# A change to a kernel

A Trainium2 kernel in raw Bass. Each change is traced through the code before it is run; then its result is given, and at the end why.

## The inputs

From the reference program:

~~~python
D_MODEL = 1024
BATCH = 1
SEQ = 512
DEPTH = 1
CHUNK = 64
Q_BLOCK = 128
EPS = 1e-6
NEG_INF = -1e30
N_ATTN_HEADS = 8
HEAD_DIM = D_MODEL // (2 * N_ATTN_HEADS)
V_HEAD_DIM = 2 * HEAD_DIM
QK_WIDTH = N_ATTN_HEADS * 2 * HEAD_DIM
ATTN_WIDTH = N_ATTN_HEADS * V_HEAD_DIM
D_RNN = (5 * D_MODEL) // 4
RNN_BLOCK = 64
N_RNN_BLOCKS = D_RNN // RNN_BLOCK
CONV_WIDTH = 4
RG_C = 8.0
N_BRANCH = 2
IN_SPLITS = (QK_WIDTH, 2 * QK_WIDTH, 2 * QK_WIDTH + ATTN_WIDTH,
             2 * QK_WIDTH + ATTN_WIDTH + D_RNN, 2 * QK_WIDTH + ATTN_WIDTH + 2 * D_RNN)
IN_COLS = 2 * QK_WIDTH + ATTN_WIDTH + 2 * D_RNN + N_BRANCH * D_MODEL
PEER_HEADS = 8
PEER_N_KEYS = 128
PEER_N_EXPERTS = PEER_N_KEYS ** 2
PEER_QDIM = 256
PEER_HALF = PEER_QDIM // 2
PEER_TOPK = 16
PEER_BLOCK = 128
MEM_LEN = 256
HEAD_DIM_2 = 64
ATTN_WIDTH_2 = D_MODEL // 2
N_Q_HEADS = ATTN_WIDTH_2 // HEAD_DIM_2
N_KV_HEADS = N_Q_HEADS // 4
Q_PER_KV = N_Q_HEADS // N_KV_HEADS
WINDOW = 128
BLOCK = 128
def setup_inputs(seed=0):
    out = dict(first_inputs(seed))
    for name, value in second_inputs(seed + 1).items():
        if name != "x":
            out[name + "_2"] = value
    return out
def setup_inputs(seed=0):
    import zlib
    import numpy as np
    out = dict(_drawn_inputs(seed))
    spreads = {}
    factors = {'b_gate': 4.836,
     'q_norm_g': 3.118,
     'k_norm_g': 2.879,
     'lambda_k2': 5.692,
     'subln_g': 2.781,
     'b_rg_a': 8.0,
     'b_rg_x': 8.0,
     'g_ffn1_2': 2.948,
     'g_mix_2': 3.229,
     'g_q_2': 8.0,
     'g_k_2': 8.0,
     'sinks_2': 200.0,
     'b_dw_2': 17.972,
     'g_conv_ln_2': 17.658,
     'b_conv_ln_2': 44.163,
     'g_mem_2': 8.0,
     'g_mq_2': 8.0,
     'g_mk_2': 8.0,
     'g_ffn2_2': 3.291}
    for name, (base, spread) in spreads.items():
        noise = np.random.default_rng([zlib.crc32(name.encode()), seed]).standard_normal(out[name].shape)
        drawn = base * np.exp(spread * noise) if base else spread * noise
        out[name] = jnp.asarray(drawn.astype(out[name].dtype))
    for name, factor in factors.items():
        out[name] = (out[name] * factor).astype(out[name].dtype)
    return out
~~~

## The kernel

This version passes the check below. Parts that the changes do not touch are left out, as marked.

~~~python
from contextlib import ExitStack
import concourse.bass as bass
from concourse import mybir
F32 = mybir.dt.float32
F32R = mybir.dt.float32r
BF16 = mybir.dt.bfloat16
U32 = mybir.dt.uint32
I32 = mybir.dt.int32
ALU = mybir.AluOpType
ACT = mybir.ActivationFunctionType
# ... lines 11 to 16 stand in the diff
INV_FREQ = [1.0, 0.1939227432012558, 0.03760603070259094, 0.007292664609849453,
            0.0014142135623842478, 0.00027424818836152554, 5.3182957344688475e-05,
            1.0313385246263351e-05]
PCOLS = {}
def _cols():
    at = 0
# ... lines 23 to 55 left out
    for step in peer_order():
# ... lines 57 to 63 left out
        for half in range(2):
# ... lines 65 to 78 left out
class Signal:
    def __init__(self, sem, step=1):
        self.sem, self.step, self.n, self.at = sem, step, 0, {}
    def up(self, *names):
        self.n += self.step
        for name in names:
            self.at[name] = self.n
        return self.sem
class Blank:
    def then_inc(self, sem, n):
        return self
# ... lines 90 to 95 left out
class Waits:
    def __init__(self, eng, units):
        self.eng, self.seen, self.units, self.j = eng, {}, units, 0
    def wait_ge(self, signal, name):
        counting = not self.eng
        v = name if isinstance(name, int) else signal.at.get(name, 0) if counting else signal.at[name]
        if v > self.seen.get(id(signal), 0) and not counting:
            self.seen[id(signal)] = v
            self.eng.wait_ge(signal.sem, v)
# ... lines 105 to 109 left out
def f(ap):
    return ap.bitcast(F32)
# ... lines 112 to 149 left out
        for _ in range(n):
# ... lines 151 to 174 left out
    for _ in side:
# ... lines 176 to 180 left out
def peer_order():
    out, s = [], 0
    def u(n):
        nonlocal s
        for _ in range(min(n, 1024 - s)):
            out.append(("u", s))
            s += 1
# ... lines 188 to 191 left out
    for n, step in enumerate((("top", 0, 0), ("top", 0, 1), ("cand", 0), ("best", 0), ("pick", 0, 0), ("pick", 0, 1), ("share", 0))):
        out.append(step + ((0, 2),))
        u((4, 4, 8, 8, 4, 4, 8)[n])
    for h in range(8):
# ... lines 196 to 203 left out
        for c, step in enumerate(("cand", "best")):
# ... lines 205 to 207 left out
            u(8 if h else 8 * c)
        for c in range(2):
# ... lines 210 to 231 stand in the diff
def mixer_unit(step, late=False):
    what, at = step[0], 1 if late else 0
    if what in ("v2", "u0", "ug0"):
        return "w_in2", {"v2": 5, "u0": 6, "ug0": 8}[what], 1024
    if what == "proj" and step[2] == at:
        x = step[1]
        return "w_in2", {"u1": 7, "ug1": 9}[x] if x in ("u1", "ug1") else IN2[x[1]], 1024
    if what == "taps" and step[2] == at:
# ... lines 240 to 245 left out
    bank = {("q", 0): (1, None), ("qs", 0): (1, ("q", 0)), ("qt", 0): (1, ("qs", 0))}
    before = {0: "kt", 1: ("qt", 0), 4: "ug0"}
# ... lines 248 to 255 left out
        bank[x] = (b, before[b])
        before[b] = x
# ... lines 258 to 365 left out
        step = next(taps, None)
# ... lines 367 to 390 left out
        for row in late:
# ... lines 392 to 401 left out
    for step in taps:
        out.append(step)
    for row in late:
        out.append(("low", row))
    for g in (side, beside):
        for _ in g:
            pass
    return out, bank
def build(nc, a, out):
    with ExitStack() as ctx:
        signals = []
        def signal(name, step=1):
            signals.append(Signal(ctx.enter_context(nc.semaphore(name)), step))
            return signals[-1]
        base = 16512
        pos = [base]
        def at(name, cols, dt, offset=None, size=4):
            off = pos[0] if offset is None else offset
            t = nc.alloc_sbuf_tensor_at(name, [128, cols], dt, offset=off)
            if offset is None:
                pos[0] += (cols * size + 31) // 32 * 32
            return t, off
        NRAW, NW = 5, 5
        raw_t, _ = at("raw", NRAW * 1024, F32)
        whl_t, _ = at("whl", NW * 2048, F32R)
        X_t, _ = at("X", 4096, F32)
        H_t, h_off = at("H", 8192, F32R)
        GA_t, _ = at("GA", 8192, F32, offset=h_off)
        S_t, s_off = at("S", 16384, F32R)
        ST_t, _ = at("ST", 16384, F32, offset=s_off)
        scr_t, scr_off = at("scr", 10 * 512, F32)
# ... lines 433 to 439 stand in the diff
        idb_t, _ = at("idb", 128, BF16, size=2)
        m2b_t, _ = at("m2b", 256, BF16, size=2)
        m1b_t, _ = at("m1b", 64, BF16, size=2)
        sm_t, _ = at("sm", 256, F32)
        su_t, _ = at("su", 256, U32)
        assert pos[0] <= nc.sbuf_usable_end
        pb = ctx.enter_context(nc.psum_tensor("pb", [128, 4096], F32))
        bank = [pb[:, 512 * i:512 * i + 512] for i in range(8)]
        gd = nc.dram_tensor("gd", [128, 128, 512], F32).ap()
        ad = nc.dram_tensor("ad", [128, 128, 512], F32).ap()
# ... lines 450 to 454 left out
        ident, ones, blk, iota = cst(C_ID, 128), cst(C_ONE, 128), cst(C_BLK, 128), cst(C_IOTA, 128)
        perm, invf, eps, eps2, hpi = cst(C_PERM, 128), cst(C_INVF, 1), cst(C_EPS, 1), cst(C_EPS2, 1), cst(C_HPI, 1)
        def cut(ap, n, w=512):
# ... lines 458 to 463 stand in the diff
        units = unit_order()
        unit_at = {u[:2]: j for j, u in enumerate(units)}
# ... lines 466 to 475 left out
        prod, act, dve, pool = signal("pe_products"), signal("act_results"), signal("dve_results"), signal("pool_results")
        w_hi, w_lo = signal("weight_high_parts"), signal("weight_low_parts")
        w_in = [signal(f"weights_landed{i}", 16) for i in range(NRAW)]
        x_in = [signal(f"x_landed{i}", 16) for i in range(4)]
        cst_in, prm_in, lam_in = signal("constants_landed", 16), signal("parameters_landed", 16), signal("lambdas_landed", 16)
        pos_in, mem_in = signal("positions_landed", 16), [signal(f"memory_landed{i}", 16) for i in range(4)]
        gate_out = [signal(f"gate_stored{i}", 16) for i in range(3)]
        gate_in = [signal(f"gate_landed{i}", 16) for i in range(4)]
# ... lines 484 to 493 stand in the diff
        rhf, rlf = cut(ST_t, 10), cut(ST_t[:, 5120:10240], 10)
# ... lines 495 to 514 left out
        posu, pt = su_t[:, 128:192], su_t[:, 192:256]
        I1, I2, TS = scr[0], scr[1], scr[2]
# ... lines 517 to 532 stand in the diff
        g_clear = gd.rearrange("i p t -> (i p t)").rearrange("(z p f) -> z p f", z=32, p=128)
        def share_of(h):
            return ST_t[:, 3264 + 64 * (h % 2):3328 + 64 * (h % 2)]
        def ga(p):
            o = (ST_t[:, 8192:16384] if p < 4 else GA_t)[:, 2048 * (p % 4):2048 * (p % 4) + 2048]
            return o[:, 0:2 * TD], o[:, 1024:1024 + 2 * TD]
# ... lines 539 to 588 left out
        def tensor(eng, e):
# ... lines 590 to 594 left out
            def linear(j, o, hh, hl, ready, done, ks=range(8), kk=8, n=T, start=True, stop=True):
                q.wait_ge(w_lo, j + 1)
                for k in ks:
                    q.wait_ge(dve, ready[k])
                    c = slice(128 * k, 128 * k + 128)
                    last = triple(o[:, 0:n], whi(j)[:, c], wlo(j)[:, c], hh[k], hl[k],
                                  start and k == 0, stop and k == kk - 1)
                if k == kk - 1:
                    last.then_inc(prod.up(("w", j), done), 1)
# ... lines 604 to 808 left out
            def experts():
                q.wait_ge(act, ("o_sq", 7))
                h2 = [("h", "2", k) for k in range(8)]
                ju = None
                for step in choice:
                    what = step[0]
                    if what == "u":
                        i, k = step[1] // 8, step[1] % 8
                        if k == 0:
                            ju = q.unit("pu", i)
                            if i > 1:
# ... lines 820 to 826 stand in the diff
                        j = q.unit("w_pq", n)
                        if n == 0:
# ... lines 829 to 835 left out
                    elif what == "sk":
# ... lines 837 to 844 left out
                        for b in range(4):
                            t = slice(128 * b, 128 * b + 128)
                            last = triple(bank[sk_bank[c]][:, t], qh[c][:, t], ql[c][:, t], whi(j), wlo(j), True, True)
# ... lines 848 to 857 stand in the diff
                        if k % 4 == 0 and n > 3:
                            q.wait_ge(act, ("put", n - 4))
# ... lines 860 to 864 left out
                for g in range(16):
                    w = wac[g % 2]
                    for half in range(2):
                        for p in range(4):
# ... lines 869 to 871 left out
                            for i in range(2):
                                for d in range(4):
                                    m = 4 * half + d
                                    if p == 0 and i == 0:
                                        if g:
# ... lines 877 to 884 stand in the diff
                                    if (g, p, i) == (15, 3, 1):
                                        q.wait_ge(dve, ("tail", 63))
                                        last = e.matmul(bank[m][:, TD:T], tail_sum[:, 128 * m:128 * m + 128], sel, start=True,
# ... lines 888 to 927 left out
            def mixer():
# ... lines 929 to 946 left out
                for step in mixing:
# ... lines 948 to 1038 left out
                    elif what == "scores":
                        n = step[1]
                        i, qb = n // 4, n % 4
                        first, _, key = mix_from(n)
# ... lines 1043 to 1071 left out
                    elif what == "values":
                        n = step[1]
                        first, _, key = mix_from(n)
# ... lines 1075 to 1099 left out
        def scalar(eng, e):
# ... lines 1101 to 1108 left out
            def run(func, o, x, own=False, **kw):
                table(func, own)
                return e.activation(o, x, func, **kw)
            def copy(o, x):
                return e.activation(o, x, ACT.Copy)
# ... lines 1114 to 1228 left out
            def first_attention():
                for step in attention:
# ... lines 1231 to 1239 left out
                    elif what == "k1":
# ... lines 1241 to 1244 left out
                        run(ACT.Square, qkf[i][2], bank[1]).then_inc(act.up(("k_sq", h)), 1)
# ... lines 1246 to 1293 left out
                    elif what == "values" and step[1] % 4 == 3:
# ... lines 1295 to 1297 left out
                        run(ACT.Square, ohf[h], obank).then_inc(act.up(("o_sq", h)), 1)
# ... lines 1299 to 1303 left out
            def merge():
                for m in range(8):
                    s = scr[m % 4]
                    q.wait_ge(gate_in[m % 4], ("gate", 8 + m))
                    run(ACT.Sigmoid, s, s, bias=prm("b_gate", m)).then_inc(act.up(("agate", m)), 1)
# ... lines 1309 to 1317 left out
            def experts():
                norm("2", scr, scr[8], bank[7], Hh, lambda: split(unit_at["w_pq", 0] + NW - 1))
                for step in choice:
                    what = step[0]
                    if what == "u":
                        i, k = step[1] // 8, step[1] % 8
                        if k == 0:
                            weights("pu", i)
                        if k == 7:
# ... lines 1327 to 1333 stand in the diff
                        if n == 0:
                            weights("w_pq", 0)
# ... lines 1336 to 1344 left out
                        weights("w_pq", n)
                    elif what == "sk":
# ... lines 1347 to 1356 stand in the diff
                        q.wait_ge(dve, ("shifted", h, b0))
                        run(ACT.Exp, soft, soft).then_inc(act.up(("shares", h, b0)), 1)
                acts(0)
                for g in range(16):
# ... lines 1361 to 1366 stand in the diff
                                gained("3", p, ("pv", 15, p), "g_ffn1_2", Hh)
                for k in range(4, 8):
                    gained("3", k, ("pv", 15, k), "g_ffn1_2", Hh)
            def acts(g, ps=range(4)):
                for p in ps:
# ... lines 1372 to 1377 left out
                    copy(wac[g % 2][0][:, 1024 * p:1024 * p + 2 * TD], ga(n)[1]).then_inc(act.up(("wact_hi", n)), 1)
            def ffn(tag):
                f_ = "1" if tag == "3" else "2"
                beside = before_mixer() if tag == "3" else iter(())
                for gi in range(4):
                    for i in range(FG[gi][0], sum(FG[gi])) if gi < 3 else ():
# ... lines 1384 to 1389 left out
                        run(ACT.Silu, s, s).then_inc(act.up(("silu", tag, i)), 1)
# ... lines 1391 to 1401 left out
            def before_mixer():
                q.wait_ge(dve, "angle")
                cs, sn = cos_t[:, 0:512], cos_t[:, 512:1024]
                run(ACT.Sin, sn, scr[1]).then_inc(act.up("sin"), 1)
                q.wait_ge(dve, "abs_angle")
                run(ACT.Sin, cs, scr[3], scale=-1.0, bias=hpi).then_inc(act.up("cos"), 1)
# ... lines 1408 to 1411 left out
            def mixer():
# ... lines 1413 to 1417 left out
                for c in range(2):
                    q.wait_ge(prod, ("mem", c))
                    copy(mklf[c], bank[2 + c][:, 0:256])
                    run(ACT.Square, mkhf[c], bank[2 + c][:, 0:256]).then_inc(act.up(("mk_sq", c)), 1)
# ... lines 1422 to 1426 left out
                for step in mixing:
# ... lines 1428 to 1433 left out
                    if what == "kraw":
                        q.wait_ge(prod, "k2")
                        copy(klf, bank[0])
                        run(ACT.Square, khf, bank[0]).then_inc(act.up("k2_sq"), 1)
# ... lines 1438 to 1448 left out
                    elif what == "glu0":
                        q.wait_ge(prod, ("ug2", 0))
                        q.wait_ge(dve, "k2_scaled")
                        run(ACT.Sigmoid, scr[7], bank[4]).then_inc(act.up(("sig", 0)), 1)
# ... lines 1453 to 1461 left out
                    elif what == "qraw":
# ... lines 1463 to 1468 left out
                        run(ACT.Square, qdf[i % 2][0], b).then_inc(act.up(("mq_sq", i)), 1)
# ... lines 1470 to 1487 left out
                    elif what == "craw":
                        q.wait_ge(prod, ("taps", 3))
                        run(ACT.Identity, ylf[5], bank[5], bias=prm("b_dw_2", 1)).then_inc(act.up("c_raw"), 1)
                    elif what == "ccentre":
                        for c in range(2):
                            q.wait_ge(dve, ("c_centre", c))
                            run(ACT.Square, yhf[4 + c], ylf[4 + c]).then_inc(act.up(("c_sq", c)), 1)
                    elif what == "csum2":
                        root(("c_ln", "c_r"), bank[mixbank["cs2"][0]], scr[6], 256, "csum2")
                    elif what == "cscale":
                        for c in range(2):
                            q.wait_ge(dve, ("c_scaled", c))
                            run(ACT.Silu, ylf[4 + c], ylf[4 + c], bias=prm("b_conv_ln_2", c)).then_inc(act.up(("c_silu", c)), 1)
# ... lines 1501 to 1503 left out
                    elif what == "soft":
                        n = step[1]
                        first, end, _ = mix_from(n)
# ... lines 1507 to 1521 left out
                    elif what == "mixed":
                        n = step[1]
                        row, t, o = mix_row(n), slice(128 * (n % 4), 128 * (n % 4) + 128), 256 * (n % 2)
                        q.wait_ge(prod, ("mvalues", n))
                        copy(ylf[row][0:64, t], obank[0:64, o:o + 128])
                        copy(ylf[row][64:128, t], obank[64:128, o + 128:o + 256]).then_inc(act.up(("mixed", n)), 1)
                        if n % 4 == 3:
                            q.wait_ge(act, ("mixed", n))
                            copy(yh[row], ylf[row]).then_inc(act.up(("y_hi", row)), 1)
# ... lines 1531 to 1542 left out
        def vector(eng, e):
            q, lo_done = Waits(eng, units), [0]
            def then(inst, *names):
                inst.then_inc(dve.up(*names), 1)
                q.wait_ge(dve, dve.n)
            def tt(o, x, y, op):
                return e.tensor_tensor(o, x, y, op)
            def ts(o, x, s1, op0, s2=None, op1=None):
# ... lines 1551 to 1558 stand in the diff
                    q.wait_ge(w_hi, j + 1)
                    tt(wlo(j), raw(j), f(whi(j)), ALU.subtract).then_inc(w_lo.up(), 1)
# ... lines 1561 to 1563 left out
            def gained(tag, k, gain, hi, lo, done):
                q.wait_ge(act, ("ghi", tag, k))
                stt(lo[k], X[k], prm(gain, k), f(hi[k]), ALU.mult, ALU.subtract).then_inc(dve.up(done), 1)
            def norm(tag, xs, gains, sq, r, hi, lo, mid=lambda: None):
                mid()
                for k in range(9):
                    if k < 8:
                        q.wait_ge(act, ("rstd", tag))
                        stt(sq[k], xs[k], gains[k], r, ALU.mult, ALU.mult).then_inc(dve.up(("scaled", tag, k)), 1)
# ... lines 1573 to 1577 left out
            def scalars():
# ... lines 1579 to 1583 left out
                e.tensor_reduce(sm_t[:, 1:2], sm_t[:, 192:256], AX_X, ALU.add).then_inc(dve.up("lambda_sums"), 1)
# ... lines 1585 to 1602 left out
            def conv4(c, beside=()):
# ... lines 1604 to 1614 left out
                stt(cv, pad[i][:, 29:541], w[0], cv, ALU.mult, ALU.add).then_inc(dve.up(("conv", c)), 1)
# ... lines 1616 to 1618 left out
            def rnn_gates(pair):
# ... lines 1620 to 1625 left out
                for c in pair:
                    m = scr[3 * (c % 2) + 2]
                    q.wait_ge(act, ("decay2", c))
                    stt(m, rhf[c], 1.0, m, ALU.add, ALU.mult).then_inc(dve.up(("mult2", c)), 1)
# ... lines 1630 to 1776 left out
            def experts():
                norm("2", X, gains("norm2_g"), scr, scr[8], Hh, Hl)
                q.wait_ge(prod, ("out", 7))
                for step in choice:
# ... lines 1781 to 1822 left out
                    elif what == "best":
# ... lines 1824 to 1828 left out
                        tt(soft, top, top[:, :, 0:1].to_broadcast([128, b1 - b0, 16]), ALU.subtract).then_inc(
# ... lines 1830 to 1843 left out
                    elif what == "share":
                        h, (b0, b1) = step[1:]
                        top, soft = TSv[:, b0:b1, h, :], share_of(h).rearrange("p (b k) -> p b k", b=4)[:, b0:b1]
                        total, at_ = sm_t[:, b0:b1], ST[:, 3392:3456].rearrange("p (b k) -> p b k", b=4)[:, b0:b1]
                        then(stt(at_, I1v[:, b0:b1, h, :], 128.0, I2v[:, b0:b1, h, :], ALU.mult, ALU.add))
                        then(stt(at_, at_, 512.0, tok[:, b0:b1], ALU.mult, ALU.add))
                        then(e.tensor_copy(place[:, b0:b1, h, :], at_))
                        q.wait_ge(act, ("shares", h, b0))
                        then(e.tensor_reduce(total, soft, AX_X, ALU.add))
# ... lines 1853 to 1864 stand in the diff
                            q.wait_ge(tail_in, "lists")
                            ts(expert, picks, 9, ALU.logical_shift_right).then_inc(dve.up("experts"), 1)
# ... lines 1867 to 1869 left out
                        tt(o1.rearrange("p (u i) -> p u i", u=4), iota.unsqueeze(1).to_broadcast([128, 4, 128]),
                           I1t[:, 4 * n:4 * n + 4].unsqueeze(2).to_broadcast([128, 4, 128]), ALU.is_equal)
# ... lines 1872 to 1875 left out
                acts(0)
                for g in range(16):
                    for half in range(2):
                        for p in range(4):
                            weights("pv", (2 * g + half) * 4 + p)
                            if half == 0 and g < 15:
# ... lines 1882 to 1888 stand in the diff
                            tt(X[m][:, t], X[m][:, t], bank[m][:, t], ALU.add).then_inc(dve.up(("pv", g, m)), 1)
# ... lines 1890 to 1899 stand in the diff
                    q.wait_ge(row_in[j % 4], ("row", j))
                    if j == 0:
                        ts(tail_sum, tail_row[0], w, ALU.mult).then_inc(dve.up(("tail", 0)), 1)
                    else:
                        q.wait_ge(dve, ("tail", j - 1))
                        stt(tail_sum, tail_row[j % 4], w, tail_sum, ALU.mult, ALU.add).then_inc(dve.up(("tail", j)), 1)
            def acts(g, ps=range(4)):
                for p in ps:
                    n = 4 * g + p
                    x, y = ga(n)
                    if n < 4:
                        q.wait_ge(gd_in[n], ("gd", n))
# ... lines 1912 to 1916 left out
            def ffn(tag):
                f_ = "1" if tag == "3" else "2"
                beside = before_mixer() if tag == "3" else iter(())
                for gi in range(4):
# ... lines 1921 to 1934 left out
                    if gi:
                        for m in range(8):
                            weights("wd" + f_, (gi - 1) * 8 + m)
                            q.wait_ge(prod, ("down", tag, gi, m))
                            stt(X[m], bank[down_bank(gi, m)], 0.5, X[m], ALU.mult, ALU.add).then_inc(
# ... lines 1940 to 1944 left out
            def before_mixer():
# ... lines 1946 to 1957 left out
                stt(r, ang, -1.0, ang, ALU.mult, ALU.max).then_inc(dve.up("abs_angle"), 1)
# ... lines 1959 to 1961 left out
            def mixer():
# ... lines 1963 to 1965 left out
                def sink(i):
                    e.tensor_copy(both[:, :, 256:257], prm("sinks_2", 2 * i, 2).unsqueeze(2)).then_inc(dve.up(("sink", i)), 1)
# ... lines 1968 to 1971 left out
                for step in mixing:
# ... lines 1973 to 1978 left out
                    if what == "kscale":
                        q.wait_ge(act, "k2_r")
                        stt(klf, klf, prm("g_k_2"), scr[7], ALU.mult, ALU.mult).then_inc(dve.up("k2_scaled"), 1)
# ... lines 1982 to 2032 left out
                    elif what == "cj":
                        j = step[1]
                        q.wait_ge(dve, ("cv", j - 1) if j else "c0")
                        stt(ylf[4], pad[0][:, 2 + j:514 + j], wd2[0][j], ylf[4], ALU.mult, ALU.add).then_inc(
                            dve.up(("cv", j)), 1)
                    elif what == "ccentre":
                        q.wait_ge(prod, "csum1")
                        for c in range(2):
                            stt(ylf[4 + c], bank[mixbank["cs1"][0]], -1.0 / 256, ylf[4 + c], ALU.mult, ALU.add).then_inc(
                                dve.up(("c_centre", c)), 1)
                    elif what == "cscale":
                        q.wait_ge(act, "c_r")
                        for c in range(2):
                            stt(ylf[4 + c], ylf[4 + c], prm("g_conv_ln_2", c), scr[6], ALU.mult, ALU.mult).then_inc(
# ... lines 2047 to 2051 left out
                    elif what == "soft":
                        n = step[1]
                        first, end, _ = mix_from(n)
# ... lines 2055 to 2059 left out
                    elif what == "weigh":
# ... lines 2061 to 2069 left out
                        tt(wide(weighed[n % 2])[:, :, k:256], exps[n % 2][:, :, k:256],
                           rc.unsqueeze(2).to_broadcast([128, 2, 256 - k]), ALU.mult).then_inc(dve.up(("mweigh", n)), 1)
# ... lines 2072 to 2077 left out
                    elif what == "low":
                        row = step[1] if step[1] < 4 else step[1] + 2
                        q.wait_ge(act, ("y_hi", row))
                        tt(yl[row], ylf[row], f(yh[row]), ALU.subtract).then_inc(dve.up(("y", row)), 1)
                for m in range(8):
# ... lines 2083 to 2085 left out
                    tt(X[m], X[m], bank[out_bank[m][0]], ALU.add).then_inc(dve.up(("x", "4", m)), 1)
# ... lines 2087 to 2090 left out
            def by_position(x, s, b, turned, sin_done, done, before=None):
# ... lines 2092 to 2094 left out
                tt(s, b, cos_t[:, 512:1024], ALU.mult).then_inc(dve.up(sin_done), 1)
                tt(x, x, cos_t[:, 0:512], ALU.mult).then_inc(dve.up(), 1)
                q.wait_ge(dve, dve.n)
                tt(x, x, s, ALU.add).then_inc(dve.up(done), 1)
# ... lines 2099 to 2105 left out
        def gpsimd(eng, e):
            q = Waits(eng, units)
            def squares(tag, xs, ready):
                for k, x in enumerate(xs):
# ... lines 2110 to 2112 left out
                    if k:
                        q.wait_ge(pool, pool.n)
                        e.tensor_tensor(sum_sq, sum_sq, one_sq, ALU.add).then_inc(
                            pool.up(*([("sq", tag)] if k == len(xs) - 1 else [])), 1)
            q.wait_ge(cst_in, "cst")
# ... lines 2118 to 2153 stand in the diff
            squares("3", X, lambda k: (dve, ("pv", 15, k)))
            q.wait_ge(prod, ("sums", "3"))
# ... lines 2156 to 2159 left out
        def sync(eng, e):
# ... lines 2161 to 2239 left out
                for m in range(8):
                    weights("w_out", m)
# ... lines 2242 to 2251 stand in the diff
                for i in (2 * p, 2 * p + 1):
                    q.wait_ge(spilled[i % 3], ("act", i))
                for o, d in ((x, gd), (y, ad)) if p > 3 else ((y, ad),):
                    e.dma_start(o.rearrange("p (i t) -> p i t", i=2), dense(d, p)).then_inc(ga_in[p % 4].up(("ga", p)), 16)
            def experts():
                for step in choice:
                    what = step[0]
                    if what == "u":
                        i, k = step[1] // 8, step[1] % 8
                        if k == 0:
# ... lines 2262 to 2286 stand in the diff
                for p in range(4):
                    load_ga(4 + p)
                for g in range(16):
                    for half in range(2):
                        for p in range(4):
                            weights("pv", (2 * g + half) * 4 + p)
                            if half == 0 and g < 14:
                                load_ga(4 * (g + 2) + p)
            def ffn(tag):
                f_ = "1" if tag == "3" else "2"
                for gi in range(4):
# ... lines 2298 to 2300 left out
                    if gi:
                        for m in range(8):
                            weights("wd" + f_, (gi - 1) * 8 + m)
                            if tag == "3" and gi == 2 and m == 0:
                                q.wait_ge(dve, ("h", "3", 7))
                                e.dma_start(scr[0].bitcast(I32), a["pos"]).then_inc(pos_in.up("positions"), 16)
# ... lines 2307 to 2341 left out
        def _(eng):
            sync(eng, eng)
        @block.scalar
        def _(eng):
            scalar(eng, eng)
        @block.vector
        def _(eng):
            vector(eng, eng)
        @block.gpsimd
        def _(eng):
            gpsimd(eng, eng)
        @block.tensor
        def _(eng):
            tensor(eng, eng)
def _layout(inputs):
# ... lines 2357 to 2387 left out
    d["sk"] = np.ascontiguousarray(z["peer_sub_keys"][0].reshape(16, 128, 128).transpose(0, 2, 1))
    d["pu"] = np.ascontiguousarray(
# ... lines 2390 to 2396 stand in the diff
        wd = tiles(z[f"w_{nm}_down_2"][0])
        full = np.zeros((24, 128, 1024), f32)
# ... lines 2399 to 2459 left out
~~~

## The check

Each version is built for the chip and then run in the instruction-level simulator with its race detector on. The run must end, and the outputs must be finite and agree with the reference within bounds. A version can fail by a data race, a semaphore race, a deadlock, NaN or inf, wrong values, a read of memory that it has not written, or a refusal by the build. The simulator fills memory that was never written with NaN and refuses most reads of bytes that still belong to an earlier tile.

## Change 1, to the kernel above

~~~diff
--- before.py
+++ after.py
@@ -11,6 +11,7 @@
 AX_X = mybir.AxisListType.X
 T = 512
 TD = 448
+UROWS = 16
 D = 1024
 EPS = 1e-6
 LAM_INIT = 0.2
@@ -210,22 +211,28 @@
             out.append(("pick", h, c, bs))
             u(8 if h else 8 * c)
         out.append(("share", h, bs))
-        u(24 if h == 7 else 8 if h else 0)
+        u(24 if h == 7 else 16 if h else 0)
     out.append(("over",))
     u(8)
     for q in range(3):
         out.append(("rows", q))
-    for q in range(16):
-        if q + 3 < 16:
+    out.append(("turn_x",))
+    for q in range(32):
+        if q + 3 < 32:
             out.append(("rows", q + 3))
         for k in range(4 * q, 4 * q + 4):
             out.append(("g", k))
             if k % 4 == 3 and q:
                 out.append(("put", q - 1))
-            u(3)
-    out.append(("put", 15))
-    u(64)
+            u(2)
+        if q == 16:
+            u(24)
+    out.append(("put", 31))
+    u(32)
     out.append(("ga",))
+    for j in range(UROWS):
+        u(8 * (127 - UROWS + j) - s)
+        out.append(("dot", j))
     u(1024)
     return out
 IN2 = (0, 1, 2, 3, 10, 11)
@@ -433,7 +440,7 @@
         scr_r, _ = at("scr_r", 10 * 512, F32R, offset=scr_off)
         pad_t, pad_off = at("pad", 2 * 544, F32)
         pad_r, _ = at("pad_r", 2 * 544, F32R, offset=pad_off)
-        place_t, _ = at("place", 512, I32, offset=pad_off)
+        place_t, _ = at("place", 576, I32, offset=pad_off)
         cst_t, _ = at("cst", NC_, F32)
         prm_t, _ = at("prm", NP, F32)
         cos_t, _ = at("rope", 1024, F32)
@@ -458,6 +465,7 @@
             return [ap[:, w * k:w * k + w] for k in range(n)]
         X = cut(X_t, 8)
         Hh, Hl = cut(H_t, 8), cut(H_t[:, 4096:8192], 8)
+        Hdh, Hdl = [x[:, 0:TD] for x in Hh], [x[:, 0:TD] for x in Hl]
         scr = cut(scr_t, 10)
         pad = cut(pad_t, 2, 544)
         ST = ST_t[:, :]
@@ -484,10 +492,11 @@
         spilled = [signal(f"acts_stored{i}", 16) for i in range(3)]
         zeroed = signal("table_of_weights_cleared", 16)
         put_in = [signal(f"shares_added{i}", 16) for i in range(3)]
-        tail_in, picked = signal("last_tokens_lists_landed", 16), [signal(f"last_tokens_acts_landed{i}", 16) for i in range(2)]
+        tail_in, half_in = signal("last_tokens_lists_landed", 16), signal("half_block_lists_landed", 16)
+        urow_in = [signal(f"rows_of_first_table_landed{i}", 16) for i in range(4)]
         row_in = [signal(f"rows_of_second_table_landed{i}", 16) for i in range(4)]
         gd_in = [signal(f"first_weights_landed{i}", 16) for i in range(4)]
-        g_out = [signal(f"shares_stored{i}", 16) for i in range(2)]
+        g_out = signal("shares_stored", 16)
         ga_in = [signal(f"acts_and_weights_landed{i}", 16) for i in range(4)]
         x_out = signal("result_stored", 16)
         rh, rl = cut(S_t, 10), cut(S_t[:, 5120:10240], 10)
@@ -517,16 +526,20 @@
         I1v, I2v, TSv = (z.rearrange("p (b h k) -> p b h k", b=4, h=8) for z in (I1, I2, TS))
         pq_bank, sk_bank = (2, 6), (3, 7)
         tok = cst(C_TOK, 4).unsqueeze(2).to_broadcast([128, 4, 16])
-        place = place_t[:, :].rearrange("p (b h k) -> p b h k", b=4, h=8)
+        place = place_t[:, 0:512].rearrange("p (b h k) -> p b h k", b=4, h=8)
         over = ST[:, 3456:3840]
         I1t, I2t, TSt = cut(over, 3, 128)
         share_t, act_t, sel, tail_w = (sm_t[:, 64 * i:64 * i + 64] for i in range(4))
         picks, expert = su_t[:, 0:64], su_t[:, 64:128]
-        place_u = place_t[:, :].bitcast(U32).rearrange("p (b h k) -> p b h k", b=4, h=8)
+        place_u = place_t[:, 0:512].bitcast(U32).rearrange("p (b h k) -> p b h k", b=4, h=8)
         tail_sum = scr_t[:, 0:1024]
         tail_row = [scr_t[:, 1024 * i + 1024:1024 * i + 2048] for i in range(4)]
-        a_rows = ad.rearrange("i p t -> (i p t)").unsqueeze(1)
-        stage = [ST[:, 3840 + 4096 * i:7936 + 4096 * i].rearrange("p (i t) -> p i t", i=128) for i in range(2)]
+        half_place = place_t[:, 512:576].rearrange("p (h k) -> p h k", h=8)
+        half_share = pad_t[:, 576:640].rearrange("p (h k) -> p h k", h=8)
+        x_tail, x_rows = ST[:, 0:1024], cos_t[:, :]
+        urow = [ST[:, 1024 * i + 1024:1024 * i + 2048] for i in range(4)]
+        uspare = ST[:, 5120:6144]
+        stage = ST[:, 3840:12032].rearrange("p (i t) -> p i t", i=128)
         hot1, hot2 = scr[3:7], cut(ST[:, 12032:14080], 4)
         gbank = [4, 5, 2, 3]
         g_rows = gd.rearrange("i p t -> (i p t)").unsqueeze(1)
@@ -820,7 +833,7 @@
                                 q.wait_ge(act, ("acts", i - 2))
                             else:
                                 q.wait_ge(dve, ("x", "1", 6 + i))
-                        linear(ju, bank[i % 2], Hh, Hl, h2, ("u", i), (k,))
+                        linear(ju, bank[i % 2], Hdh, Hdl, h2, ("u", i), (k,), n=TD)
                     elif what == "pq":
                         h, c = step[1:]
                         n = 2 * h + c
@@ -848,10 +861,18 @@
                         last.then_inc(prod.up(("w", j), ("sk", n)), 1)
                     elif what == "over":
                         q.wait_ge(dve, ("shared", 7, 1))
-                        for z in range(3):
-                            c = slice(128 * z, 128 * z + 128)
-                            last = e.transpose(bank[6][:, c], (I1, I2, TS)[z][:, 384:512], ident)
+                        for b in (2, 3):
+                            for z in range(3):
+                                c = slice(128 * z, 128 * z + 128)
+                                last = e.transpose(bank[9 - b][:, c], (I1, I2, TS)[z][:, 128 * b:128 * b + 128], ident)
                         last.then_inc(prod.up("over"), 1)
+                    elif what == "turn_x":
+                        q.wait_ge(dve, "over")
+                        q.wait_ge(dve, "x_tail")
+                        for k in range(8):
+                            c = slice(128 * (k % 4), 128 * (k % 4) + 128)
+                            last = e.transpose(bank[6 + k // 4][:, c], x_tail[:, 128 * k:128 * k + 128], ident)
+                        last.then_inc(prod.up("turn_x"), 1)
                     elif what == "g":
                         k, n = step[1], step[1] // 4
                         c = slice(128 * (k % 4), 128 * (k % 4) + 128)
@@ -877,8 +898,8 @@
                                             q.wait_ge(dve, ("pv", g - 1, m))
                                         else:
                                             q.wait_ge(act, ("acts", 127))
-                                            q.wait_ge(act, ("put", 15))
-                                            q.wait_ge(dve, "over")
+                                            q.wait_ge(act, ("put", 31))
+                                            q.wait_ge(act, "x_rows")
                                     r = slice(1024 * p + TD * i, 1024 * p + TD * i + TD)
                                     last = triple(bank[m][:, 0:TD], whi(j, 512 * i + 128 * d, 128), wlo(j, 512 * i + 128 * d, 128),
                                                   w[0][:, r], w[1][:, r], p == 0 and i == 0, p == 3 and i == 1)
@@ -1327,7 +1348,7 @@
                             q.wait_ge(prod, ("u", i))
                             if i > 2:
                                 q.wait_ge(spilled[i % 3], ("act", i - 3))
-                            run(ACT.Gelu_apprx_tanh, scr[7 + i % 3], bank[i % 2]).then_inc(act.up(("acts", i)), 1)
+                            run(ACT.Gelu_apprx_tanh, scr[7 + i % 3][:, 0:TD], bank[i % 2][:, 0:TD]).then_inc(act.up(("acts", i)), 1)
                     elif what == "pq":
                         h, c = step[1:]
                         n = 2 * h + c
@@ -1347,10 +1368,15 @@
                         weights("sk", 2 * step[1] + step[2])
                     elif what == "put":
                         n = step[1]
-                        g = n % 8
+                        g = n % 16
                         q.wait_ge(prod, ("g", n))
-                        copy(stage[n // 8 % 2][:, :, 4 * g:4 * g + 4].rearrange("p i u -> p u i"),
+                        if n > 15:
+                            q.wait_ge(g_out, ("g", 0))
+                        copy(stage[:, :, 4 * g:4 * g + 4].rearrange("p i u -> p u i"),
                              bank[gbank[n % 4]].rearrange("p (u i) -> p u i", u=4)).then_inc(act.up(("put", n)), 1)
+                    elif what == "turn_x":
+                        q.wait_ge(prod, "turn_x")
+                        copy(x_rows, pb[:, 3072:4096]).then_inc(act.up("x_rows"), 1)
                     elif what == "best":
                         h, (b0, b1) = step[1:]
                         soft = share_of(h)[:, 16 * b0:16 * b1]
@@ -1361,6 +1387,9 @@
                     for half in range(2):
                         for p in range(4):
                             weights("pv", (2 * g + half) * 4 + p)
+                            if 8 * g + 4 * half + p == 52:
+                                q.wait_ge(dve, ("dot", 63))
+                                run(ACT.Gelu_apprx_tanh, act_t, act_t).then_inc(act.up("tail_acts"), 1)
                             if half == 0 and g < 15:
                                 acts(g + 1, (p,))
                             elif half and g == 15:
@@ -1551,8 +1580,8 @@
                 if op1 is None:
                     return e.tensor_scalar(o, x, s1, None, op0)
                 return e.tensor_scalar(o, x, s1, s2, op0, op1)
-            def stt(o, x, s, y, op0, op1):
-                return e.scalar_tensor_tensor(out=o, in0=x, scalar=s, in1=y, op0=op0, op1=op1)
+            def stt(o, x, s, y, op0, op1, **kw):
+                return e.scalar_tensor_tensor(out=o, in0=x, scalar=s, in1=y, op0=op0, op1=op1, **kw)
             def split(upto):
                 while lo_done[0] < min(upto, len(units)):
                     j = lo_done[0]
@@ -1853,12 +1882,27 @@
                         then(e.reciprocal(total, total))
                         then(tt(top, soft, total.unsqueeze(2).to_broadcast([128, b1 - b0, 16]), ALU.mult),
                              ("shared", h, 1), *([("shared", h, 0)] if b0 == 0 else []))
+                        if b1 == 4:
+                            e.tensor_copy(half_place[0:64, h, :], place[0:64, 2, h, 0:8])
+                            e.tensor_copy(half_share[0:64, h, :], TSv[0:64, 2, h, 0:8]).then_inc(dve.up(("half", h)), 1)
                     elif what == "over":
                         e.tensor_copy(picks[64:128, :].rearrange("p (h k) -> p h k", h=8), place_u[64:128, 3, :, 8:16])
                         e.tensor_copy(share_t[64:128, :].rearrange("p (h k) -> p h k", h=8), TSv[64:128, 3, :, 8:16])
                         tt(sel, ident[:, 0:64], ident[:, 64:128], ALU.add).then_inc(dve.up("tails"), 1)
                         q.wait_ge(prod, "over")
-                        then(e.tensor_copy(over, bank[6][:, 0:384]), "over")
+                        over3 = over.rearrange("p (z t) -> p z t", z=3)
+                        for b in (2, 3):
+                            s = 64 * (3 - b)
+                            e.tensor_copy(over3[:, :, 64 * (b - 2):64 * (b - 2) + 64],
+                                          bank[9 - b][:, 0:384].rearrange("p (z t) -> p z t", z=3)[:, :, s:s + 64]).then_inc(
+                                dve.up(*(["over"] if b == 3 else [])), 1)
+                        q.wait_ge(dve, "over")
+                        xt = x_tail.rearrange("p (k a t) -> p k a t", k=8, a=2)
+                        xh, xl = (f(H_t[:, 4096 * i:4096 * i + 4096]).rearrange("p (k t) -> p k t", k=8)[:, :, TD:T] for i in range(2))
+                        for i in range(2):
+                            tt(xt[:, :, i, :], xh, xl, ALU.add).then_inc(dve.up(*(["x_tail"] if i else [])), 1)
+                    elif what == "dot":
+                        dot(step[1], urow[step[1] % 4], uspare)
                     elif what == "rows":
                         n = step[1]
                         if n == 4:
@@ -1882,7 +1926,10 @@
                                 acts(g + 1, (p,))
                             elif half and g == 15:
                                 gained("3", p, "g_ffn1_2", Hh, Hl, ("h", "3", p))
-                            tail(8 * g + 4 * half + p - 40)
+                            slot = 8 * g + 4 * half + p
+                            if slot < 64 - UROWS:
+                                dot(slot + UROWS, tail_row[slot % 4], tail_sum)
+                            tail(slot - 54)
                         for d in range(4):
                             m, t = 4 * half + d, slice(0, TD if g < 15 else T)
                             q.wait_ge(prod, ("pv", g, m))
@@ -1890,10 +1937,15 @@
                             if g == 15 and m > 4:
                                 gained("3", m - 1, "g_ffn1_2", Hh, Hl, ("h", "3", m - 1))
                 gained("3", 7, "g_ffn1_2", Hh, Hl, ("h", "3", 7))
+            def dot(j, row, spare):
+                q.wait_ge(act, "x_rows")
+                q.wait_ge(urow_in[j % 4], ("row", j))
+                if j:
+                    q.wait_ge(dve, ("dot", j - 1))
+                stt(spare, row, 1.0, x_rows, ALU.mult, ALU.mult, accum_out=act_t[:, j:j + 1]).then_inc(dve.up(("dot", j)), 1)
             def tail(j):
                 if j == -1:
-                    q.wait_ge(picked[0], ("pick", 62))
-                    q.wait_ge(picked[1], ("pick", 63))
+                    q.wait_ge(act, "tail_acts")
                     then(tt(tail_w, share_t, act_t, ALU.mult))
                 elif 0 <= j < 64:
                     w = tail_w[:, j:j + 1]
@@ -2118,36 +2170,43 @@
             squares("2", X, lambda k: (dve, ("x", "1", k)))
             q.wait_ge(zeroed, "cleared")
             for h in range(8):
-                for b in range(3):
-                    q.wait_ge(dve, ("shared", h, b // 2))
+                for b in range(2):
+                    q.wait_ge(dve, ("shared", h, 0))
                     if h:
                         q.wait_ge(put_in[b], ("g", h - 1))
                     for k in range(16):
                         e.indirect_dma_start(g_rows, bass.IndirectOffsetOnAxis(ap=place[:, b, h, k:k + 1], axis=0),
                                              TSv[:, b, h, k:k + 1], None, compute_op=ALU.add).then_inc(
                             put_in[b].up(("g", h)), 16)
-            q.wait_ge(prod, ("g", 15))
+                q.wait_ge(dve, ("half", h))
+                q.wait_ge(half_in, ("half", h))
+                if h:
+                    q.wait_ge(put_in[2], ("g", h - 1))
+                for k in range(8):
+                    e.indirect_dma_start(g_rows, bass.IndirectOffsetOnAxis(ap=half_place[:, h, k:k + 1], axis=0),
+                                         half_share[:, h, k:k + 1], None, compute_op=ALU.add).then_inc(
+                        put_in[2].up(("g", h)), 16)
+            q.wait_ge(prod, ("g", 31))
             q.wait_ge(prod, ("sk", 15))
-            for i in range(2):
-                q.wait_ge(g_out[i], ("g", i))
+            q.wait_ge(g_out, ("g", 1))
             for b in range(3):
                 q.wait_ge(put_in[b], ("g", 7))
             for p in range(4):
                 e.dma_start(ga(p)[0].rearrange("p (i t) -> p i t", i=2), dense(gd, p)).then_inc(gd_in[p].up(("gd", p)), 16)
             q.wait_ge(tail_in, "lists")
             q.wait_ge(dve, "experts")
-            for i in range(3):
-                q.wait_ge(spilled[(125 + i) % 3], ("act", 125 + i))
-            for j in range(64):
-                if j > 1:
-                    q.wait_ge(picked[j % 2], ("pick", j - 2))
-                e.indirect_dma_start(act_t[:, j:j + 1], None, a_rows,
-                                     bass.IndirectOffsetOnAxis(ap=picks[:, j:j + 1], axis=0)).then_inc(
-                    picked[j % 2].up(("pick", j)), 16)
-            q.wait_ge(prod, "over")
+            q.wait_ge(prod, "turn_x")
             for j in range(64):
                 if j > 3:
-                    q.wait_ge(dve, ("tail", j - 4))
+                    q.wait_ge(dve, ("dot", j - 4))
+                if j == UROWS:
+                    for i in range(3):
+                        q.wait_ge(spilled[(125 + i) % 3], ("act", 125 + i))
+                e.indirect_dma_start(urow[j % 4] if j < UROWS else tail_row[j % 4], None, a["pu_rows"],
+                                     bass.IndirectOffsetOnAxis(ap=expert[:, j:j + 1], axis=0)).then_inc(
+                    urow_in[j % 4].up(("row", j)), 16)
+            for j in range(64):
+                q.wait_ge(dve, ("tail", j - 4) if j > 3 else ("dot", 60 + j))
                 e.indirect_dma_start(tail_row[j % 4], None, a["pv_rows"],
                                      bass.IndirectOffsetOnAxis(ap=expert[:, j:j + 1], axis=0)).then_inc(
                     row_in[j % 4].up(("row", j)), 16)
@@ -2242,10 +2301,9 @@
             def load_ga(p):
                 x, y = ga(p)
                 if p < 4:
-                    q.wait_ge(prod, ("g", 15))
+                    q.wait_ge(prod, ("g", 31))
                     q.wait_ge(prod, ("sk", 15))
-                    for i in range(2):
-                        q.wait_ge(g_out[i], ("g", i))
+                    q.wait_ge(g_out, ("g", 1))
                 else:
                     q.wait_ge(dve, ("wact", (p - 4) // 4, p % 4))
                     q.wait_ge(prod, ("u", 127))
@@ -2262,25 +2320,30 @@
                             weights("pu", i)
                         if k == 7:
                             q.wait_ge(act, ("acts", i))
-                            e.dma_start(ad[i, :, :], scr[7 + i % 3]).then_inc(spilled[i % 3].up(("act", i)), 16)
+                            e.dma_start(ad[i, :, 0:TD], scr[7 + i % 3][:, 0:TD]).then_inc(spilled[i % 3].up(("act", i)), 16)
                     elif what == "pq":
                         weights("w_pq", 2 * step[1] + step[2])
                         if step[1:] == (0, 0):
                             weights("w_pq", 1)
                     elif what == "sk":
                         weights("sk", 2 * step[1] + step[2])
+                    elif what == "share" and step[2][1] == 4:
+                        h = step[1]
+                        q.wait_ge(dve, ("shared", h, 1))
+                        e.dma_start(half_place[64:128, h, :], place[0:64, 2, h, 8:16]).then_inc(half_in.up(("half", h)), 16)
+                        e.dma_start(half_share[64:128, h, :], TSv[0:64, 2, h, 8:16]).then_inc(half_in.up(("half", h)), 16)
                     elif what == "over":
                         q.wait_ge(dve, "tails")
                         e.dma_start(picks[0:64, :].rearrange("p (h k) -> p h k", h=8), place_u[64:128, 3, :, 0:8]).then_inc(
                             tail_in.up("lists"), 16)
                         e.dma_start(share_t[0:64, :].rearrange("p (h k) -> p h k", h=8), TSv[64:128, 3, :, 0:8]).then_inc(
                             tail_in.up("lists"), 16)
-                    elif what == "put" and step[1] % 8 == 7:
-                        i = step[1] // 8
+                    elif what == "put" and step[1] % 16 == 15:
+                        i = step[1] // 16
                         q.wait_ge(zeroed, "cleared")
                         q.wait_ge(act, ("put", step[1]))
-                        e.dma_start(gd[:, :, 384 + 32 * i:416 + 32 * i].rearrange("i p t -> p i t"), stage[i % 2]).then_inc(
-                            g_out[i % 2].up(("g", i)), 16)
+                        e.dma_start(gd[:, :, 320 + 64 * i:384 + 64 * i].rearrange("i p t -> p i t"), stage).then_inc(
+                            g_out.up(("g", i)), 16)
                     elif what == "ga":
                         for p in range(4):
                             load_ga(p)
@@ -2390,7 +2453,7 @@
         z["peer_u"][0].reshape(128, 128, 8, 128).transpose(0, 3, 2, 1).reshape(128, 128, 1024))
     d["pv"] = np.ascontiguousarray(
         z["peer_v"][0].reshape(16, 4, 2, 128, 2, 512).transpose(0, 4, 1, 3, 2, 5).reshape(128, 128, 1024))
-    d["pv_rows"] = z["peer_v"][0]
+    d["pu_rows"], d["pv_rows"] = z["peer_u"][0], z["peer_v"][0]
     for fo, nm in (("1", "ffn1"), ("2", "ffn2")):
         d["wg" + fo] = tiles(z[f"w_{nm}_gate_2"][0])
         d["wu" + fo] = tiles(z[f"w_{nm}_up_2"][0])
~~~

### Trace

1. Hunks in order.
   - `UROWS = 16`. The choice order gets 32 groups, `turn_x` and `dot` steps.
   - `place_t` grows to 576 columns over `pad`. `Hdh`/`Hdl` are 448-wide cuts.
   - Signals: `half_in`, four `urow_in`, one `g_out`; `picked` goes.
   - New views: `half_place`, `half_share`, `x_tail`, `x_rows`, `urow`, `uspare`, and a single `stage`.
   - Tensor: u products of 448 columns, `over` in banks 6 and 7, `turn_x` in 6 and 7, new waits before `pv`.
   - Scalar: narrower Gelu, `put` waits `g_out`, `x_rows` copy, Gelu on `act_t` at slot 52.
   - Vector: half-block copies, `over` gather, `x_tail`, `dot`, moved `tail`.
   - Pool: half-block scatters, row loads from `pu_rows`.
   - Sync: narrow spills, half-block DMAs, two stage stores. Layout: `pu_rows`.

2. Order. Groups 0..31 cover k = 0..127. `("dot", j)` follows `u(8 * (111 + j) - s)`: dot 0 at s = 920, dot 15 at s = 1008, and `u(1024)` finishes. A negative count gives an empty range.

3. Tokens of `over`. For b = 2 the transposes go to bank 7 and s = 64, giving tokens 320..383 in columns 0:64. For b = 3, bank 6 and s = 0 give 384..447 in columns 64:128. Puts 0..15 fill 64 stage columns, stored at 320:384; puts 16..31 go to 384:448. Scatters cover 0..255 and the half block 256..319. Nothing is missed or doubled.

4. Is the single `stage` overwritten while it is stored? It spans ST 3840:12032, 8192 columns = 128 × 64. Scalar at put 16 has `q.wait_ge(g_out, ("g", 0))`, value 16. Sync issues that store after `("put", 15)`, a step earlier in the same order, so no cycle follows. Store 1 needs put 31, after that wait, so the shared signal never has both stores open.

5. Half-block memory. `half_place` is columns 512:576 and `half_share` 576:640 of a 1088-column region, so they are disjoint from each other and from `place` at 0:512. Vector writes partitions 0:64 with lists 0:8. Sync moves lists 8:16 into partitions 64:128 after `("shared", h, 1)`, and the `place` write is waited inside `then`. Each head has its own columns. One scatter addresses token p with expert k at partition p and expert 8+k at partition 64+p, different table elements. Data placement holds.

6. `x_tail` and `turn_x`. Hi plus lo over columns 448:512 for k = 0..7 is written twice, to a = 0 and a = 1, so each transpose yields 128 rows whose dims 128k.. match `peer_u`. Banks 6 and 7 are reused after waits on dve `"over"` and `"x_tail"`. Scalar reads `pb[:, 3072:4096]`; the Trainium skill's advanced details say trn2 may read multiple banks in one instruction. The first pv group waits `"x_rows"` before those banks are rewritten. The later rope values overwrite `x_rows` after the pv loop, past dot 63.

7. `urow` and `uspare` at ST 1024:6144 overlap `over` and `stage`. Pool waits `("g", 31)`, `g_out` 1 and `"turn_x"` before row 0, and each dot waits its row, so the overlap is ordered. For j = 16 onward the rows land in scr 2..9; spills 125..127 are waited at j == 16, and share scatters and list copies were waited earlier. `ga(p)` for p < 4 begins at 8192, disjoint from these rows. The `wac` addresses are left out.

8. Dot and tail slots. Dots 0..15 use `urow[j % 4]`; slot 0 does dot 16 in `tail_row[0]`, matching Pool's j % 4. Slot 47 does dot 63. Scalar waits it at slot 52, and vector's `tail(-1)` at slot 53 waits `"tail_acts"`. `tail(0)` is slot 54, `tail(63)` slot 117. Pool loads second-table rows 0..3 after dots 60..63. `expert` is waited, and no removed `picked` wait has a remaining user. No cycle shows.

9. Does `urow_in` keep one row open per signal? Row j waits `("dot", j - 4)`, and that dot waited row j-4. Yes: four signals, one open load each. `put_in[2]` likewise waits the previous head's full total before new scatters.

10. Does `half_in` keep the same discipline? Sync does, per head:
`q.wait_ge(dve, ("shared", h, 1))`, then two DMAs each with `half_in.up(("half", h)), 16`.
Head 0 adds 0→32, head 1 adds 32→64, head 7 ends at 256. Pool waits 32 for head 0, 64 for head 1, 256 for head 7. These waits are the only readers of the signal in the printed lines.

11. Can head 1's increments arrive before Pool's wait for 32 is met? Sync issues them once vector reaches `("shared", 1, 1)`. The printed share and best lines of vector wait on scalar and vector itself, with nothing from Pool and no `half_in`. Pool meanwhile issues 32 indirect DMAs for head 0 before its half wait, and for later heads waits `put_in` first. So nothing makes Pool's wait precede head 1's issue.

12. Does the shared sync queue repair that? The Trainium skill on DMA engines says completion is not FIFO per issuing engine, and that two DMAs in flight sharing one semaphore can satisfy the earlier wait with the later one's engine completions. If head 1's copies were in flight beside head 0's, 32 could be composed of head 0's `half_place` copy plus part of head 1's, with head 0's `half_share` copy unfinished. Pool would then scatter from partitions 64:128 too early. Heads 1..6 have the same shape; head 7 has no follower.

13. Could the sync engine's weight loads between shares order it? They tie it to weight consumers, none of which is Pool in the printed lines. Part of `weights` is left out, so whether its waits carry the half-list completion back to sync is not shown. The suspicion stands.

14. Weighing. Token coverage, stage reuse, row buffers and slot arithmetic all hold. The remaining suspicion is `half_in`: a wait for one head's 32 that the next head's increments might meet. It would be the same for heads 0..6, though actual stale data would need unlucky completion. The underlying memory hazard would be a consequence of that ambiguous wait, so a semaphore race is the expected first report.

Verdict before the run: it fails with a semaphore race (chance of passing: 30 in 100).

### Result

The version passed the check.

## Why change 1 passed

A near version read memory that it had not written, or went out of bounds:

~~~text
RuntimeError: Attempt to read data for sbuf tensor GA_53 (id: 10) accessed memory that's potentially conflicting with
  - H_52 (line 427, 
~~~

From that version to this one:

~~~diff
--- before.py
+++ after.py
@@ -1899,5 +1899,5 @@
                         q.wait_ge(dve, "over")
                         xt = x_tail.rearrange("p (k a t) -> p k a t", k=8, a=2)
-                        xh, xl = (GA_t[:, 4096 * i:4096 * i + 4096].rearrange("p (k t) -> p k t", k=8)[:, :, TD:T] for i in range(2))
+                        xh, xl = (f(H_t[:, 4096 * i:4096 * i + 4096]).rearrange("p (k t) -> p k t", k=8)[:, :, TD:T] for i in range(2))
                         for i in range(2):
                             tt(xt[:, :, i, :], xh, xl, ALU.add).then_inc(dve.up(*(["x_tail"] if i else [])), 1)
~~~

The easiest place to break was the new read of the normed activations for `x_tail`. `GA_t` and `H_t` are two tensors at one offset (`offset=h_off`). When `"over"` runs, those bytes were last written as H, and the u products still read `Hdh` and `Hdl`.

The near version took `xh, xl` from `GA_t`. The checker refused a read of GA whose bytes potentially conflict with H. This version reads `f(H_t[:, 4096 * i:4096 * i + 4096])`, the owning tensor bitcast to F32, and only that line differs. The rule, that bytes are read under the tensor that owns them, comes from the message and the stated check. GA's bytes are first filled by `load_ga` for p > 3, which waits for `("u", 127)`, after this read.

The other new buffers are ordered: `stage` by `q.wait_ge(g_out, ("g", 0))`, and the row buffers by `"turn_x"`, `g_out` 1 and `("dot", j - 4)`.

`half_in` is not closed by a printed signal from Pool to sync. The run shows only that this checker did not object. Likely the weight loads that sync issues between two heads' copies order it. The Trainium skill's DMA page says completion is not FIFO per issuing engine, but also that an SDMA engine's increment lands only after every earlier write from that engine.

The trace in hindsight. Step 12 decided the forecast. It asked "Does the shared sync queue repair that?" and answered with the DMA page's rule for silicon. Step 14 then made this "the expected first report", assuming without support that no wait in the weight loads orders one head's copies before the next head's. No printed line states the checker's rule there. What the print does show is that all `half_in` increments come from sync alone, in head order, with the next head's `cand`, `best` and `pick` steps between. Not that order but the waits of the weight loads, which the print leaves out, made the finding a doubt, not a certain report, and its rank was too high.

Step 6 checked the columns of `x_tail` but never which name owns the bytes. `GA_t, _ = at("GA", 8192, F32, offset=h_off)` next to `f(H_t[...])` would have shown both the risk and its closure. The numbers in steps 3, 4 and 8 recount correctly.

To carry over. When a change reads a region that two tensors alias, check that the read uses the name under which the live bytes were written. When one queue's DMAs share a semaphore, follow every wait that the issuing engine passes between them, those of its other loads included, before forecasting a semaphore race.
